# A change to a kernel

A Trainium2 kernel in raw Bass. Each change is traced through the code before it is run; then its result is given, and at the end why.

## The inputs

From the reference program:

~~~python
D_MODEL = 2048
BATCH = 1
SEQ = 256
DEPTH = 1
DEC_BATCH = 8
DEC_SEQ = 1
PAST_LEN = 2048
PAGE_SIZE = 128
D_MIX = D_MODEL
W_LRU = D_MIX // 2
W_SSD = D_MIX - W_LRU
LRU_HEADS = 16
LRU_BLOCK = W_LRU // LRU_HEADS
LRU_C = 8.0
SSD_HEAD_DIM = 64
SSD_HEADS = W_SSD // SSD_HEAD_DIM
SSD_GROUPS = 2
SSD_HPG = SSD_HEADS // SSD_GROUPS
SSD_STATE = 128
SSD_CHUNK = 128
CONV_W = 4
SSD_CONV_DIM = W_SSD + 2 * SSD_GROUPS * SSD_STATE
IN_COLS = 2 * W_LRU + W_SSD + SSD_CONV_DIM + SSD_HEADS
D_FF = 5632
N_MOD = 9
EPS = 1e-6
kernel_name = "hymba_style_rglru_ssd_macaron_decoder_step"
~~~

The reference program's inputs, by name, type and shape:

~~~text
x_prompt: float32 [1, 256, 2048]
x_sample: float32 [8, 1, 2048]
c_prompt: float32 [1, 2048]
c_sample: float32 [8, 2048]
state_lru_h: float32 [1, 8, 1024]
state_lru_conv: float32 [1, 8, 3, 1024]
state_ssm: float32 [1, 8, 16, 64, 128]
state_ssd_conv: float32 [1, 8, 3, 1536]
w_ada: float32 [1, 2048, 18432]
b_ada: float32 [1, 18432]
g_ffn1: float32 [1, 2048]
w_up1: float32 [1, 2048, 11264]
w_down1: float32 [1, 5632, 2048]
g_mix: float32 [1, 2048]
w_in: float32 [1, 2048, 4624]
lru_conv_w: float32 [1, 4, 1024]
lru_conv_b: float32 [1, 1024]
lru_wa: float32 [1, 16, 64, 64]
lru_ba: float32 [1, 1024]
lru_wi: float32 [1, 16, 64, 64]
lru_bi: float32 [1, 1024]
lru_lambda: float32 [1, 1024]
ssd_conv_w: float32 [1, 4, 1536]
ssd_conv_b: float32 [1, 1536]
ssd_dt_bias: float32 [1, 16]
ssd_A_log: float32 [1, 16]
ssd_D: float32 [1, 16]
ssd_norm_g: float32 [1, 1024]
w_out: float32 [1, 2048, 2048]
g_ffn2: float32 [1, 2048]
w_up2: float32 [1, 2048, 11264]
w_down2: float32 [1, 5632, 2048]
w_ada_f: float32 [2048, 4096]
b_ada_f: float32 [4096]
g_final: float32 [2048]
~~~

## The kernel

This version passes the check below. Parts that the changes do not touch are left out, as marked.

~~~python
from contextlib import ExitStack, contextmanager
import concourse.bass as bass
from concourse import mybir
F32 = mybir.dt.float32
F32R = mybir.dt.float32r
ALU = mybir.AluOpType
ACT = mybir.ActivationFunctionType
AX_X = mybir.AxisListType.X
P = 128
D = 2048
KD = D // P
NT = 256
NB = 8
COLS = NT + NB
FF = 5632
# ... lines 16 to 18 left out
UPS = KC // 2
DNS = KD // 2
W = 1024
KW = W // P
NHEAD = 16
NSTATE = 128
# ... lines 25 to 29 left out
PAIR = 256
# ... lines 31 to 73 left out
ROW_AT, ROW_COPIES, ROW_TILES, ROWS = packed(blocks_of_rows())
# ... lines 75 to 83 left out
class Chain:
    def __init__(self, eng, sem):
        self.eng, self.sem, self.n = eng, sem, 0
    def add(self, ins):
# ... lines 88 to 92 left out
    def link(self, ins):
        self.add(ins)
        self.wait()
# ... lines 96 to 102 left out
def build(nc, ins, outs):
    with ExitStack() as ctx:
        def sb(name, shape, dt=F32):
            return ctx.enter_context(nc.sbuf_tensor(name, shape, dt))
        def sem(name):
            return ctx.enter_context(nc.semaphore(name))
# ... lines 109 to 118 left out
        ident = sb("ident", [P, P])
        tri = sb("tri", [P, P])
        ones = sb("ones", [P, P])
# ... lines 122 to 129 left out
        ntile = sb("ntile", [P, 4, NT])
# ... lines 131 to 150 left out
            ("ada_s", [P, 2, D], F32), ("ada_sum_s", [P, 512], F32), ("ada_more", [P, 2, D], F32),
            ("rowbuf", [P, ROW_TILES, P], F32), ("xrows", [P, 2, D], F32)])
        _, _, yrows, ysrow = layout([
# ... lines 154 to 160 stand in the diff
            ("cin", [P, 2, 2, CPAD], F32), ("cfull", [P, 2, COUT], F32),
            ("cval", [P, 2, COLS], F32),
            ("xdt", [P, W], F32), ("xdec", [P, W], F32), ("btok", [P, 2, P], F32),
            ("cbm", [P, 2, P], F32), ("s0", [P, KW, P], F32), ("s0t", [P, W], F32),
            ("state", [P, 4, 4, NSTATE], F32), ("spread_b", [P, 4, NSTATE], F32),
            ("spread_c", [P, 4, NSTATE], F32), ("gates_w", [P, 2, KW, P], F32),
# ... lines 167 to 179 stand in the diff
        dexp = sumsq[0:NB, :, 0:P].rearrange("p a (b h) -> p a b h", h=NHEAD)
        outrow = xdt[:, 0:OUT_TILES * P].rearrange("p (a n) -> p a n", n=P)
        dmat = xdec[:, 0:4 * P].rearrange("p (r j n) -> p r j n", r=2, j=2)
        cexp = xdec[:, 4 * P:6 * P].rearrange("p (j n) -> p j n", j=2)
        main = ctx.enter_context(nc.psum_tensor("main", [P, 4, 512], F32))
        b4, b5, b6, b7 = (ctx.enter_context(nc.psum_tensor(f"b{n}", [P, 512], F32))
# ... lines 186 to 203 left out
        abs_ready, decl_sub, decl_ready, dexp_ready = sem("abs_ready"), sem("decl_sub"), sem("decl_ready"), sem("dexp_ready")
        samp_spread, samp_placed = sem("samp_spread"), sem("samp_placed")
        mix_init, gates_zero, gates_in = sem("mix_init"), sem("gates_zero"), sem("gates_in")
        hist_ready, captured = sem("hist_ready"), sem("captured")
# ... lines 208 to 220 stand in the diff
        z_tanh, sz_ready = sem("z_tanh"), sem("sz_ready")
        out_turned, out_rows_ready, stored = sem("out_turned"), sem("out_rows_ready"), sem("stored")
        y_turned = sem("y_turned")
        y_rows_even, y_rows_odd = sem("y_rows_even"), sem("y_rows_odd")
        h_captured, xdt_ready = sem("h_captured"), sem("xdt_ready")
# ... lines 226 to 304 left out
        def unit_source(seg, i, k, j):
            kind, _, _, per, _, _, _, what = seg
            if kind == "up":
                f, c, at = what
                col = i * (per * PAIR) + ((c * UPS + at + k) * PAIR + (0 if j < 2 else FF))
# ... lines 310 to 317 left out
            t, half = what, j // 2
            col = {"xbc": 3 * W + (2 * t + half) * PAIR, "z": 2 * W + (2 * t + half) * PAIR,
# ... lines 320 to 352 left out
        def _(sp):
            def ada_load(a, vec, k):
                if not isinstance(a, int) or a >= 2:
                    sp.wait_ge(ada_used, a - 1)
                if isinstance(vec, int) and vec >= SHF:
                    src = w_ada_f[:, k, (vec - SHF) * D:(vec - SHF + 1) * D]
                elif isinstance(vec, int):
                    src = w_ada[:, k, vec * D:(vec + 1) * D]
                else:
                    src = w_ada[:, k, bass.ds(vec * D, D)]
# ... lines 363 to 399 left out
        def _(pool):
# ... lines 401 to 414 left out
            def history(idx):
# ... lines 416 to 420 left out
                src = smallcol(name, NB * 3 * kk).rearrange("p (b w t) -> p t b w", w=3, t=kk)
                for j in range(2):
                    ins_ = pool.tensor_copy(windows(idx % 2)[:, j, :, 0:3], src[:, t + j, :, :])
                ins_.then_inc(hist_ready, 1)
            def capture(idx):
# ... lines 426 to 429 left out
                for j in range(2):
# ... lines 431 to 434 left out
                    ins_ = pool.tensor_copy(dst[:, t + j, :, :], windows(idx % 2)[:, j, :, 1:4])
# ... lines 436 to 473 left out
        def _(act):
            ch = Chain(act, act_chain)
            A = nc.scalar.activation
# ... lines 477 to 490 left out
            def ada_copy(vec):
                act.wait_ge(ada_used, vec * KD + KD)
                A(ada_sum[:, :], b4[:, :], ACT.Copy).then_inc(ada_copied, 1)
            def norm_std(n, width):
                act.wait_ge(sumsq_spread, n)
                A(rstd[:, :], b6[:, 0:COLS], ACT.Sqrt, bias=eps[:, 0:1], scale=1.0 / width).then_inc(std_ready, 1)
            def norm_hi(shift, a0, s, inserts):
                act.wait_ge(aff_ready, a0 + 1)
                A(h_hi[:, :, NT:COLS], samp[:, :, :], ACT.Copy).then_inc(hhi_ready, 1)
                for k in range(KD):
                    act.wait_ge(aff_ready, a0 + 2 + k)
                    A(h_hi[:, k, 0:NT], ntile[:, k % 4, :], ACT.Identity,
                      bias=mods[:, shift, k, 0:1]).then_inc(hhi_ready, 1)
# ... lines 504 to 509 left out
            A(cT[:, :, 0:9], small[:, 0:9 * KD].rearrange("p (r k) -> p k r", k=KD), ACT.Silu).then_inc(c_ready, 1)
            row_copies(act, False, other_rows)
            for n, name in enumerate(("ssd_dt_bias", "ssd_A_log", "ssd_D")):
                act.dma_start(heads_row[0:1, n * NHEAD:(n + 1) * NHEAD], ins[name]).then_inc(other_rows, 16)
# ... lines 514 to 517 left out
            def conv_first(idx):
# ... lines 519 to 526 left out
                A(cin[:, r, :, CW - 1:SAMP0], main[:, 2 * par:2 * par + 2, 0:NT], ACT.Copy)
                A(windows(r)[:, :, :, CW - 1], main[:, 2 * par:2 * par + 2, NT:COLS], ACT.Copy).then_inc(drained[par], 1)
# ... lines 529 to 532 left out
                for j in range(2):
                    w, b = conv_params(idx, j)
                    A(cfull[:, j, :], cin[:, r, j, 0:COUT], ACT.Identity, bias=b,
                      scale=w(0)).then_inc(conv0_ready, 1)
            def xbc_silu(idx):
# ... lines 538 to 547 stand in the diff
                    act.wait_ge(hl_ready, t // 2)
                for gt, bank in ((0, b4), (1, b7)):
                    A(th[:, gt, t % 2, :], bank[:, 0:COLS], ACT.Tanh, bias=half_b[:, gt, t:t + 1],
                      scale=0.5).then_inc(gate_taken, 1)
# ... lines 552 to 555 left out
                    act.wait_ge(st_out[n % 4], 16 * (n // 4))
                act.dma_start(state[:, n % 4, :, :], ssm_in[t][:, bs, :]).then_inc(st_in[n % 4], 16)
            def state_store(n):
                t, bs = item_place(n)
# ... lines 560 to 566 stand in the diff
            def act_tasks(kind, t, j):
                u = 4 * t + j
                if kind == "dt" and j == 3:
                    act.wait_ge(piece_used, 8 * S_DT + 8)
                    A(dtq, main[:, 0, 0:COLS], ACT.Copy).then_inc(drained[0], 1)
                    conv_first(1)
                    act.wait_ge(gates_zero, 1)
                    for gt, name in enumerate(("lru_wa", "lru_wi")):
                        for half in range(2):
                            o64 = 64 * half
                            act.dma_start(gates_w[o64:o64 + 64, gt, :, o64:o64 + 64],
                                          ins[name][0].rearrange("(t q) i j -> q i t j", q=2)[half]).then_inc(gates_in, 16)
                if kind == "xbc":
# ... lines 580 to 587 left out
                    if u == 5:
                        act.wait_ge(abs_ready, 1)
                        A(sp3[:, :], sp2[:, :], ACT.Exp, scale=-1.0)
                        A(exp_a[:, :], heads[:, 1, :], ACT.Exp).then_inc(dt_exp, 1)
                    if u == 9:
                        act.wait_ge(decl_sub, 1)
                        A(decl[:, :, :], decl[:, :, :], ACT.Exp)
                        A(tot[:, :], b7[:, 48:64], ACT.Exp)
                        A(sp4[0:NB, 0:NHEAD], dA[0:NB, 2, :], ACT.Exp).then_inc(decl_ready, 1)
                if kind in ("lru", "z"):
# ... lines 598 to 604 left out
                    if r == 2:
                        for g in range(2):
                            act.wait_ge(st_made, 1)
                            A(s0t[:, g * 512:(g + 1) * 512], (b5, b6)[g][:, :], ACT.Copy).then_inc(st_placed, 1)
                    if r == 3:
                        act.wait_ge(st_made, 2)
                        for g in range(2):
                            A(s0[:, 4 * g:4 * g + 4, :], (b5, b6)[g][:, :].rearrange("p (t n) -> p t n", n=P),
# ... lines 613 to 617 left out
                if kind == "lru":
                    if j == 1:
                        conv_first(6 + t)
                    if j >= 2:
# ... lines 622 to 638 stand in the diff
                    act.wait_ge(piece_used, 8 * S_OUT - 2)
                    for k in range(4):
                        A(h_hi[:, k, :], out_l[:, k, :], ACT.Copy).then_inc(hhi_ready, 1)
                if kind == "z" and u in Z_SLOTS:
# ... lines 643 to 645 left out
                    act.wait_ge(out_l_ready, 4)
                    if p_:
                        act.wait_ge(sz_ready, p_)
                    A(silu_g[:, :, :], main[:, 2 * par:2 * par + 2, 0:COLS], ACT.Tanh, scale=0.5).then_inc(z_tanh, 1)
                if kind == "z" and u == 7:
                    norm_std(3, W)
                    for k in range(4, KW):
                        A(h_hi[:, k, :], out_l[:, k, :], ACT.Copy).then_inc(hhi_ready, 1)
                    act.wait_ge(piece_used, 8 * S_OUT)
                    for k in range(KW):
                        act.wait_ge(aff_ready, 2 * 17 + k + 1)
                        A(h_hi[:, KW + k, :], xbc[:, k, :], ACT.Copy).then_inc(hhi_ready, 1)
                if kind == "out":
                    if u == 2:
                        act.wait_ge(out_turned, 2)
                        A(outrow[:, 0:4, :], b5[:, :].rearrange("p (a n) -> p a n", n=P), ACT.Copy)
                        A(outrow[:, 4, :], b6[:, 0:P], ACT.Copy).then_inc(out_rows_ready, 1)
# ... lines 663 to 674 left out
            for n, seg in enumerate(plan):
                kind, s_first, count, per, vec0, _, _, what = seg
                nxt = last_kind(n)
                for i, last in turns(act, seg, peel_first=n == 0, peel_last=differs(n)):
                    for k in range(per):
                        s, e_, o_, par = at_step(seg, i, k)
                        follows = nxt if last and k == per - 1 else PIECE_KIND[kind]
                        for j in range(4):
                            pieces_ahead(s, j, PIECE_KIND[kind], follows)
                            if kind == "up" and j == 1:
                                act.wait_ge(piece_used, s * 8 + 4)
                                act.wait_ge(drained[1], o_)
                                A(silu_g[:, :, :], main[:, 0:2, 0:COLS], ACT.Silu).then_inc(drained[0], 1)
# ... lines 688 to 696 left out
            for q in range(KW + 2):
                for k in (2 * q, 2 * q + 1):
                    if k < KD:
                        act.wait_ge(aff_ready, AFF_FINAL + k + 1)
                        A(ntile[:, k % 4, :], ntile[:, k % 4, :], ACT.Identity,
                          bias=mods[:, SHF, k, 0:1]).then_inc(hhi_ready, 1)
# ... lines 703 to 711 left out
        def _(dve):
            ch = Chain(dve, dve_chain)
            TT, TS, STT = dve.tensor_tensor, dve.tensor_scalar, dve.scalar_tensor_tensor
# ... lines 715 to 729 left out
            def mod_place(vec):
                dve.wait_ge(ada_turned, vec + 1)
                src = b4[:, :].rearrange("p (q j r) -> p q j r", q=4, j=4)[:, :, :, 0:9]
                dst = mods[:, bass.ds(vec, 1), :, :].rearrange("p a (j q) r -> p (a q) j r", q=4)
                bias = small[:, bass.ds(vec * KD + ROW_AT["b_ada"], KD)].rearrange(
                    "p (j q) -> p q j", q=4).unsqueeze(3).to_broadcast([P, 4, 4, 9])
                for q in range(4):
                    ins_ = TT(dst[:, q, :, :], src[:, q, :, :], bias[:, q, :, :], ALU.add)
# ... lines 738 to 805 left out
            for k in range(0, KD, 2):
# ... lines 807 to 809 left out
                else:
                    TT(sumsq[:, :, :], sumsq[:, :, :], part2[:, :, :], ALU.add).then_inc(sumsq_ready, 1)
# ... lines 812 to 815 left out
            def conv_taps(idx):
                r = idx % 2
                if 0 < idx <= 6:
                    dve.wait_ge(xbc_ready, idx)
# ... lines 820 to 832 left out
                for j in range(2):
                    tap, _ = conv_params(idx, j)
                    STT(cval[:, j, 0:NT], cin[:, r, j, 3:3 + NT], tap(3), cfull[:, j, 0:NT], ALU.mult, ALU.add)
                    win = cfull[:, j, SAMP0 - 0:SAMP0 + 4 * NB - 3:4]
                    STT(cval[:, j, NT:COLS], windows(r)[:, j, :, 3], tap(3), win,
                        ALU.mult, ALU.add).then_inc(conv_ready, 1)
            def halves(dst, src_of):
                for q in range(2):
                    last = dve.tensor_copy(dst[64 * q:64 * q + 64], src_of(q))
                return last
            def prep(c):
                dve.wait_ge(prep_turned, c + 1)
                dve.tensor_copy(btok[:, :, :], b4[:, 0:2 * P].rearrange("p (g n) -> p g n", g=2))
                TT(cbm[:, :, :], b4[:, 2 * P:4 * P].rearrange("p (g n) -> p g n", g=2),
                   tri[:, :].unsqueeze(1).to_broadcast([P, 2, P]), ALU.mult)
                for g in range(2):
                    TT(xdt[:, g * 512:(g + 1) * 512].rearrange("p (h n) -> p h n", n=64),
                       (b5, b6)[g][:, :].rearrange("p (h n) -> p h n", n=64),
                       spt[:, c * NHEAD + 8 * g:c * NHEAD + 8 * g + 8].unsqueeze(2).to_broadcast([P, 8, 64]),
                       ALU.mult).then_inc(xdt_ready, 1)
# ... lines 853 to 865 stand in the diff
                if k >= 8:
# ... lines 867 to 887 stand in the diff
                dve.wait_ge(st_prod, n + 1)
                dve.tensor_reduce(samp[:, 4 * g + i, 4 * half:4 * half + 4], prod[n % 2], AX_X, ALU.add).then_inc(st_sum, 1)
            def dve_tasks(kind, t, j, s, o_, e_):
# ... lines 891 to 893 left out
                if kind == "xbc":
                    if j in (1, 3) and u != 3:
                        conv_taps(2 * t + j // 2)
                    if u == 4:
                        dve.wait_ge(dt_turned, 1)
                        dve.wait_ge(mix_init, 1)
                        TT(spt[:, 0:32].rearrange("p (c h) -> p c h", c=2),
                           b6[:, 0:2 * P].rearrange("p (c h) -> p c h", c=2)[:, :, P - NHEAD:P],
                           heads[:, 0:1, :].to_broadcast([P, 2, NHEAD]), ALU.add)
                        TT(spt[0:NB, 32:48], b6[0:NB, 3 * P - NHEAD:3 * P], heads[0:NB, 0, :], ALU.add)
                        ch.link(TS(spt[:, 48:56], smallcol("lru_lambda", KW), -1.0, None, ALU.mult))
                        STT(sp2[:, :], spt[:, :], -1.0, spt[:, :], ALU.mult, ALU.max).then_inc(abs_ready, 1)
                    if u == 5:
                        dve.wait_ge(dt_exp, 1)
                        ch.link(TS(sp2[:, :], sp3[:, :], 2.0, None, ALU.add))
                        ch.link(dve.reciprocal(sp2[:, :], sp2[:, :]))
                        ch.link(TT(sp2[:, :], sp2[:, :], sp3[:, :], ALU.mult))
                        ch.link(TT(sp3[:, :], sp2[:, :], sp2[:, :], ALU.mult))
                        ch.link(TS(sp4[:, :], sp3[:, :], 1.0 / 17, None, ALU.mult))
                        for odd in (15, 13, 11, 9, 7, 5, 3):
                            ch.link(STT(sp4[:, :], sp4[:, :], 1.0 / odd, sp3[:, :], ALU.add, ALU.mult))
# ... lines 915 to 930 stand in the diff
                        halves(dfeat, lambda q: heads[64 * q:64 * q + 64, 2, q:NHEAD:2])
                        idb = ident[0:NB, 0:NB].unsqueeze(2).to_broadcast([NB, NB, NHEAD])
                        TT(dexp[:, 0, :, :], idb, spt[0:NB, 32:48].unsqueeze(1).to_broadcast([NB, NB, NHEAD]), ALU.mult)
                        TT(dexp[:, 1, :, :], idb, sp4[0:NB, 0:NHEAD].unsqueeze(1).to_broadcast([NB, NB, NHEAD]),
                           ALU.mult).then_inc(dexp_ready, 1)
                    if u == 10:
                        dve.wait_ge(samp_spread, 1)
                        for a, dst in ((0, dts_f), (1, dcs_f)):
                            v = b6[:, a * P:(a + 1) * P].rearrange("p (b t q) -> p t b q", b=NB, q=2)
                            last = halves(dst, lambda q: v[64 * q:64 * q + 64, :, :, q])
                        last.then_inc(samp_placed, 1)
                if kind in ("lru", "z"):
# ... lines 943 to 962 stand in the diff
                        item_y(r - 8)
                    if 4 <= r <= 11:
                        item_m(r - 4)
# ... lines 966 to 969 left out
                    if r == 14:
                        dve.wait_ge(st_made, 3)
                        dve.wait_ge(st_placed, 4)
                        ch.link(TT(s0[:, :, :], s0[:, :, :], cdf[:, :].unsqueeze(2).to_broadcast([P, KW, P]), ALU.mult))
                        TT(s0[:, 0:4, :], s0[:, 0:4, :], b5[:, :].rearrange("p (t n) -> p t n", n=P), ALU.add)
                        TT(s0[:, 4:8, :], s0[:, 4:8, :], b6[:, :].rearrange("p (t n) -> p t n", n=P),
                           ALU.add).then_inc(prep_done, 1)
                if kind == "lru" and j == 1:
                    conv_taps(6 + t)
                if (kind == "lru" and t) or kind == "z":
# ... lines 980 to 987 stand in the diff
                        h0v = smallcol("state_lru_h", NB * KW).rearrange("p (b t) -> p t b", t=KW)[:, 2 * q:2 * q + 2, :]
                        ch.link(TT(rec[:, :, NT:COLS], aa[:, :, NT:COLS], h0v, ALU.mult))
                        TT(rec[:, :, NT:COLS], rec[:, :, NT:COLS], th[:, 0, :, NT:COLS], ALU.add).then_inc(hl_ready, 1)
                        dve.wait_ge(hl_ready, q + 1)
                        dve.wait_ge(drained[1], DRAIN_GL + q + 1)
                        TT(out_l[:, 2 * q:2 * q + 2, :], gel[:, :, :], rec[:, :, :], ALU.mult).then_inc(out_l_ready, 1)
# ... lines 994 to 1006 stand in the diff
                    TT(h_lo[:, k, :], out_l[:, k, :], h_hi[:, k, :].bitcast(F32), ALU.subtract).then_inc(h_ready, 1)
                if kind == "z" and u == 7:
                    for k in range(4):
                        out_l_lo(k)
                if kind == "z" and u in Z_SLOTS:
# ... lines 1012 to 1017 left out
                    STT(silu_g[:, :, :], silu_g[:, :, :], 1.0, main[:, 2 * par:2 * par + 2, 0:COLS],
                        ALU.add, ALU.mult).then_inc(drained[par], 1)
                    dve.wait_ge(drained[par], Z_AT[p_ // 2][1 + par] + 1)
                    dve.wait_ge(y_placed, 8 + 2 * p_ + 2)
                    v = xbc[:, 2 * p_:2 * p_ + 2, 0:NT]
                    dve.tensor_copy(zs[:, 2 * p_:2 * p_ + 2, :], silu_g[:, :, NT:COLS])
                    STT(v, v, 0.5, silu_g[:, :, 0:NT], ALU.mult, ALU.mult).then_inc(sz_ready, 1)
# ... lines 1025 to 1027 left out
                if kind == "z" and u == 7:
# ... lines 1029 to 1034 left out
                    dve.tensor_reduce(sumsq[:, 0, NT:COLS], samp[:, 0:KW, :].rearrange("p t b -> p b t"),
                                      AX_X, ALU.add).then_inc(sumsq_ready, 1)
# ... lines 1037 to 1041 left out
                    for k in range(KW + 1):
# ... lines 1043 to 1045 left out
                        if k:
                            dve.wait_ge(hhi_ready, 2 * 17 + KW + k)
                            TT(h_lo[:, KW + k - 1, :], xbc[:, k - 1, :], h_hi[:, KW + k - 1, :].bitcast(F32),
                               ALU.subtract).then_inc(h_ready, 1)
# ... lines 1050 to 1128 left out
        def _(pe):
            MM = nc.tensor.matmul
# ... lines 1131 to 1134 left out
            def ada_product(vec, k, first=False):
                if first:
                    src = (ada, ada_more)[(k // 2) % 2]
                    pe.wait_ge(first_landed[k % 4], 16 * (vec * 4 + k // 4 + 1))
                else:
                    src = ada
# ... lines 1141 to 1146 left out
                for j in range(4):
                    last = MM(b4[32 * j:32 * j + 32, :], cT[:, k, :], src[:, k % 2, j * 512:(j + 1) * 512],
                              start=k == 0, stop=k == KD - 1, tile_position=(0, 32 * j))
                last.then_inc(ada_used, 1)
            def ada_turn(vec):
                pe.wait_ge(ada_copied, vec + 1)
                for q in range(4):
                    last = turn(b4[:, q * P:(q + 1) * P], ada_sum[:, q * P:(q + 1) * P])
# ... lines 1155 to 1159 left out
            def piece(s, m, kind, par, h_base=None, act_base=None, before=None, in_act=False):
# ... lines 1161 to 1167 left out
                for kk in range(PIECES[kind][m]):
# ... lines 1169 to 1174 left out
                    for half in range(wide // P):
# ... lines 1176 to 1180 left out
                        last = MM(out, wl, hi[:, k, :], start=False, stop=k == total - 1)
                last.then_inc(piece_used, 1)
            def rows_batch(b):
# ... lines 1184 to 1186 left out
                if b == 0:
                    pe.wait_ge(consts_ready, 1)
                    pe.wait_ge(c_rows, 16 * len([c for c in ROW_COPIES if c[2] < C_TILES]))
                    for tile in range(C_TILES):
                        last = turn(bank[:, tile * P:(tile + 1) * P], rowbuf[:, tile, :])
                elif b > KD // 2:
                    b -= KD // 2
                    pe.wait_ge(other_rows, OTHER_ROWS)
                    for n, tile in enumerate(range(C_TILES + 4 * (b - 1), min(C_TILES + 4 * b, ROW_TILES))):
                        rows = min(P, ROWS - tile * P)
                        last = (turn if rows == P else turn_part)(
                            bank[:, n * P:n * P + rows], rowbuf[0:rows, tile, :], *([rows] if rows < P else []))
                else:
                    pe.wait_ge(x_rows, 32)
                    k = 2 * (b - 1)
                    for kk in range(2):
                        for c in range(2):
                            last = turn(bank[:, kk * NT + c * P:kk * NT + (c + 1) * P],
                                        xrows[:, c, (k + kk) * P:(k + kk + 1) * P])
                last.then_inc(rows_turned, 1)
            rows_batch(0)
            batches = 1 + N_ROWB + KD // 2
            for k in range(KD):
# ... lines 1210 to 1212 left out
                if k == 2 + batches - 1:
                    MM(b7[:, 0:3 * NHEAD], ones[0:1, :], heads_row[0:1, :], start=True, stop=True).then_inc(heads_spread, 1)
# ... lines 1215 to 1219 left out
            def prep(c):
                cs = slice(c * P, (c + 1) * P)
                if c == 0:
                    pe.wait_ge(xbc_ready, 6)
                    pe.wait_ge(samp_placed, 1)
                else:
                    pe.wait_ge(y_placed, 8)
                    pe.wait_ge(gate_taken, 12)
                for g in range(2):
                    turn(b4[:, g * P:(g + 1) * P], xbc[:, 8 + g, cs])
                    MM(b4[:, (2 + g) * P:(3 + g) * P], xbc[:, 8 + g, cs], xbc[:, 10 + g, cs], start=True, stop=True)
                for t in range(KW):
                    last = turn((b5, b6)[t // 4][:, (t % 4) * P:(t % 4 + 1) * P], xbc[:, t, cs])
                last.then_inc(prep_turned, 1)
            def states(c):
                pe.wait_ge(prep_done, c + 1)
                pe.wait_ge(st_placed, 2 + 2 * c)
                for t in range(KW):
                    last = MM((b5, b6)[t // 4][:, (t % 4) * P:(t % 4 + 1) * P], xdec[:, t * P:(t + 1) * P],
                              btok[:, t // 4, :], start=True, stop=True)
                last.then_inc(st_made, 1)
            def states_turned():
                pe.wait_ge(prep_done, 1)
                for g in range(2):
                    last = MM((b5, b6)[g][:, :], btok[:, g, :], xdec[:, g * 512:(g + 1) * 512], start=True, stop=True)
                last.then_inc(st_made, 1)
            def bcast(k):
                c, t = k // 8, k % 8
# ... lines 1248 to 1258 stand in the diff
                              start=True, stop=True)
                last.then_inc(bc_made, 1)
            def y_item(k):
                c, t = k // 8, k % 8
                pe.wait_ge(m_ready, k + 1)
                if k:
                    pe.wait_ge(y_placed, k)
                for j in range(2):
                    h = 2 * t + j
                    last = MM(b6[64 * j:64 * j + 64, 0:P], xdt[:, 64 * h:64 * h + 64], dmat[:, k % 2, j, :],
                              start=True, stop=c == 0)
                for j in range(2 * c):
                    h = 2 * t + j
# ... lines 1272 to 1284 stand in the diff
                if t:
                    pe.wait_ge(gate_taken, 2 * t)
                if t % 2 == 0:
                    pe.wait_ge(spread_done, t + 2)
# ... lines 1289 to 1292 left out
                MM(b4[:, 0:COLS], gates_w[:, 0, t, :], cval[:, t % 2, :], start=True, stop=True)
                MM(b7[:, 0:COLS], gates_w[:, 1, t, :], cval[:, t % 2, :], start=True, stop=True).then_inc(gate_made, 1)
            def pe_tasks(kind, t, j, e_):
                u = 4 * t + j
                if kind == "xbc":
# ... lines 1298 to 1303 left out
                    if u == 7:
# ... lines 1305 to 1307 left out
                        MM(b7[:, 32:64], ones[:, :], both, start=True, stop=True).then_inc(cs_spread, 1)
# ... lines 1309 to 1312 left out
                if kind in ("lru", "z"):
# ... lines 1314 to 1328 left out
                    if r == 14:
                        states(1)
                    if 15 <= r <= 22:
# ... lines 1332 to 1338 stand in the diff
                    pe.wait_ge(captured, 10)
                    pe.wait_ge(h_captured, 4)
                    for tile in range(OUT_TILES):
                        bank = (b5, b6)[tile // 4]
                        if tile == 4:
                            pe.wait_ge(std_ready, 3)
                        last = turn(bank[:, (tile % 4) * P:(tile % 4 + 1) * P], outcol[:, tile * P:(tile + 1) * P])
                        if tile == 3 or tile == OUT_TILES - 1:
                            last.then_inc(out_turned, 1)
# ... lines 1348 to 1384 left out
            for q in range(KW):
# ... lines 1386 to 1388 left out
                for kk in range(2):
                    for c in range(2):
                        last = turn(main[:, q % 4, c * NT + kk * P:c * NT + (kk + 1) * P],
# ... lines 1392 to 1404 left out
def kernel(**inputs):
# ... lines 1406 to 1411 left out
    for name in _INS:
        a = _np.ascontiguousarray(inputs[name])
        arrays[f"in_{name}"] = a
        ins[name] = nc.dram_tensor(f"in_{name}", a.shape, _mybir.dt.from_np(a.dtype), kind="ExternalInput").ap()
# ... lines 1416 to 1420 left out
~~~

## The check

Each version is built for the chip and then run in the instruction-level simulator with its race detector on. The run must end, and the outputs must be finite and agree with the reference within bounds. A version can fail by a data race, a semaphore race, a deadlock, NaN or inf, wrong values, a read of memory that it has not written, or a refusal by the build. The simulator fills memory that was never written with NaN and refuses most reads of bytes that still belong to an earlier tile. The race detector takes semaphore waits and drains, with what follows from them, as order. Queue order serves between TensorE's matmuls and transposes, except in the row-tile case below; on another engine it does not order a compute instruction's write after an earlier compute instruction's read, whatever the distance. It also counts as data races, when nothing orders them, two engines on one PSUM bank and 32-partition quadrant, reads included; two matmuls from different row tiles of one tiling mode into one bank and quadrant; and two Pool instructions in which different Q7 cores both read or both write the same 16 partitions, the cores being counted from each operand's start partition. A wait on an engine's compute instruction covers its earlier compute instructions. Most reads of SBUF or PSUM bytes last written under another tensor's name are refused, padding included.

## Change 1, to the kernel above

~~~diff
--- before.py
+++ after.py
@@ -154,7 +154,7 @@
             ("ada_e", [P, 2, D], F32), ("ada_sum_e", [P, 512], F32),
             ("yrows", [P, 2, D], F32), ("ysrow", [P, P], F32)])
         (xbc, out_l, cin, cfull, cval, xdt, xdec, btok, cbm, s0, s0t, state, spread_b, spread_c,
-         gates_w, th, rec, dA, spt, sp2, sp3, sp4, lam2, half_b, exp_a, cst, decl, tot, cdf, dfeat,
+         gates_w, th, rec, dA, spt, sp2, sp3, sp4, lam2, half_b, exp_a, ncst, decl, tot, cdf, dfeat,
          dts_f, dcs_f, xsdt, zs) = layout([
             ("xbc", [P, KX, COLS], F32),
             ("out_l", [P, KW, COLS], F32),
@@ -167,13 +167,13 @@
             ("th", [P, 2, 2, COLS], F32), ("rec", [P, 2, COLS], F32),
             ("dA", [P, 3, NHEAD], F32), ("spt", [P, 56], F32),
             ("sp2", [P, 56], F32), ("sp3", [P, 56], F32), ("sp4", [P, 56], F32),
-            ("lam2", [P, KW], F32), ("half_b", [P, 2, KW], F32), ("exp_a", [P, NHEAD], F32),
-            ("cst", [P, 2, NHEAD], F32), ("decl", [P, 2, NHEAD], F32), ("tot", [P, NHEAD], F32),
+            ("lam2", [P, 2, KW], F32), ("half_b", [P, 2, KW], F32), ("exp_a", [P, NHEAD], F32),
+            ("ncst", [P, 2, NHEAD], F32), ("decl", [P, 2, NHEAD], F32), ("tot", [P, NHEAD], F32),
             ("cdf", [P, KW], F32), ("dfeat", [P, KW], F32),
             ("dts_f", [P, KW, NB], F32), ("dcs_f", [P, KW, NB], F32), ("xsdt", [P, KW, NB], F32),
             ("zs", [P, KW, NB], F32)])
-        diag, prod_even = (ntile[:, 2 * a:2 * a + 2, :].rearrange("p a n -> p (a n)")
-                      .rearrange("p (b n) -> p b n", n=NSTATE) for a in (0, 1))
+        prod_even = (ntile[:, 2:4, :].rearrange("p a n -> p (a n)")
+                     .rearrange("p (b n) -> p b n", n=NSTATE))
         prod = [prod_even, part2.rearrange("p a n -> p (a n)")[:, 0:512].rearrange("p (b n) -> p b n", n=NSTATE)]
         gel, aa = silu_g, part
         dtq = part2[:, 0, :]
@@ -208,13 +208,13 @@
         conv0_ready, conv_ready, xbc_ready = sem("conv0_ready"), sem("conv_ready"), sem("xbc_ready")
         prep_turned, prep_done = sem("prep_turned"), sem("prep_done")
         st_made, st_placed = sem("st_made"), sem("st_placed")
-        bc_made, d_ready, e_ready, cexp_raw, m_ready = (sem(n) for n in (
-            "bc_made", "d_ready", "e_ready", "cexp_raw", "m_ready"))
+        bc_made, e_ready, cexp_raw, m_ready = (sem(n) for n in (
+            "bc_made", "e_ready", "cexp_raw", "m_ready"))
         y_made, y_placed = sem("y_made"), sem("y_placed")
         gate_made, gate_taken, decay_tanh, decay_ready, sqrt_ready, hl_ready, out_l_ready, ix_ready = (
             sem(n) for n in ("gate_made", "gate_taken", "decay_tanh", "decay_ready", "sqrt_ready",
                              "hl_ready", "out_l_ready", "ix_ready"))
-        diag_ready, diag_spread, spread_done = sem("diag_ready"), sem("diag_spread"), sem("spread_done")
+        col_spread, spread_done = sem("col_spread"), sem("spread_done")
         st_in = [sem(f"st_in{i}") for i in range(4)]
         st_out = [sem(f"st_out{i}") for i in range(4)]
         st_new, st_prod, st_sum = sem("st_new"), sem("st_prod"), sem("st_sum")
@@ -538,10 +538,14 @@
                 act.wait_ge(conv_ready, 2 * (idx + 1))
                 A(xbc[:, 2 * idx:2 * idx + 2, :], cval[:, :, :], ACT.Silu).then_inc(xbc_ready, 1)
             def item_exp(k):
-                act.wait_ge(d_ready, k + 1)
+                c, t = k // 8, k % 8
+                act.wait_ge(bc_made, k + 1)
                 if k >= 8:
                     A(cexp, b5[:, 0:2 * P].rearrange("p (j n) -> p j n", j=2), ACT.Exp).then_inc(cexp_raw, 1)
-                A(dmat[:, k % 2, :, :], dmat[:, k % 2, :, :], ACT.Exp).then_inc(e_ready, 1)
+                for j in range(2):
+                    ins_ = A(dmat[:, k % 2, j, :], b5[:, j * P:(j + 1) * P], ACT.Exp,
+                             bias=ncst[:, c, 2 * t + j:2 * t + j + 1])
+                ins_.then_inc(e_ready, 1)
             def gate_tanh(t):
                 act.wait_ge(gate_made, t + 1)
                 if t % 2 == 0 and t:
@@ -560,7 +564,7 @@
                 act.wait_ge(st_new, n + 1)
                 act.dma_start(ssm_out[t][:, bs, :], state[:, n % 4, :, :]).then_inc(st_out[n % 4], 16)
             def spread_copy(n, dst):
-                act.wait_ge(diag_spread, n + 1)
+                act.wait_ge(col_spread, n + 1)
                 if n >= 2:
                     act.wait_ge(st_prod, 4 * (n // 2))
                 A(dst.rearrange("p b n -> p (b n)"), b7[:, :], ACT.Copy).then_inc(spread_done, 1)
@@ -622,17 +626,23 @@
                         gate_tanh(2 * t + j - 2)
                     if j == 3:
                         act.wait_ge(gate_taken, 4 * (t + 1))
+                        if t:
+                            act.wait_ge(hl_ready, t)
                         for h in range(2):
-                            A(th[:, 0, h, :], th[:, 0, h, :], ACT.Tanh, bias=lam2[:, 2 * t + h:2 * t + h + 1],
-                              scale=lam2[:, 2 * t + h:2 * t + h + 1]).then_inc(decay_tanh, 1)
+                            by = lam2[:, 1, 2 * t + h:2 * t + h + 1]
+                            A(aa[:, h, :], th[:, 0, h, :], ACT.Exp, bias=by, scale=by).then_inc(decay_ready, 1)
+                        for h in range(2):
+                            by = lam2[:, 0, 2 * t + h:2 * t + h + 1]
+                            act.wait_ge(decay_ready, 2 * t + h + 1)
+                            A(th[:, 0, h, :], th[:, 0, h, :], ACT.Tanh, bias=by, scale=by).then_inc(decay_tanh, 1)
                 if (kind == "lru" and j == 0 and t) or (kind == "z" and u == 0):
                     q = t - 1 if kind == "lru" else 3
                     act.wait_ge(piece_used, 8 * (S_LRU + q) + 8)
                     if q:
                         act.wait_ge(out_l_ready, q)
                     A(gel[:, :, :], main[:, 2:4, 0:COLS], ACT.Gelu_apprx_tanh).then_inc(drained[1], 1)
-                    act.wait_ge(decay_ready, q + 1)
-                    A(th[:, 0, :, :], th[:, 0, :, :], ACT.Sqrt).then_inc(sqrt_ready, 1)
+                    act.wait_ge(decay_tanh, 2 * (q + 1))
+                    A(th[:, 0, :, :], th[:, 0, :, :], ACT.Sqrt, scale=0.25).then_inc(sqrt_ready, 1)
                 if kind == "lru" and j < 2:
                     spread_copy(2 * t + j, (spread_b, spread_c)[j][:, :, :])
                 if kind == "z" and u == 7:
@@ -853,13 +863,6 @@
                 dve.wait_ge(xdt_ready, 2 * c + 2)
                 TT(xdec[:, :].rearrange("p (h n) -> p h n", n=64), xdt[:, :].rearrange("p (h n) -> p h n", n=64),
                    decl[:, c, :].unsqueeze(2).to_broadcast([P, NHEAD, 64]), ALU.mult).then_inc(prep_done, 1)
-            def item_decay(k):
-                c, t = k // 8, k % 8
-                dve.wait_ge(bc_made, k + 1)
-                for j in range(2):
-                    ins_ = TS(dmat[:, k % 2, j, :], b5[:, j * P:(j + 1) * P],
-                              cst[:, c, 2 * t + j:2 * t + j + 1], 0.0, ALU.subtract, ALU.min)
-                ins_.then_inc(d_ready, 1)
             def item_m(k):
                 c, t = k // 8, k % 8
                 g = t // 4
@@ -867,21 +870,13 @@
                     dve.wait_ge(cexp_raw, k - 7)
                     TT(cexp, cexp, xbc[:, 10 + g, c * P:(c + 1) * P].unsqueeze(1).to_broadcast([P, 2, P]), ALU.mult)
                 dve.wait_ge(e_ready, k + 1)
-                TT(dmat[:, k % 2, :, :], dmat[:, k % 2, :, :],
-                   cbm[:, g, :].unsqueeze(1).to_broadcast([P, 2, P]), ALU.mult).then_inc(m_ready, 1)
+                STT(dmat[:, k % 2, :, :], dmat[:, k % 2, :, :], 1.0,
+                    cbm[:, g, :].unsqueeze(1).to_broadcast([P, 2, P]), ALU.min, ALU.mult).then_inc(m_ready, 1)
             def item_y(k):
                 c, t = k // 8, k % 8
                 dve.wait_ge(y_made, k + 1)
                 v = xbc[:, t, c * P:(c + 1) * P]
                 STT(v, v, dfeat[:, t:t + 1], b6[:, 0:P], ALU.mult, ALU.add).then_inc(y_placed, 1)
-            def make_diag(n):
-                q, cc = n // 2, n % 2
-                g, half = q // 2, q % 2
-                if n:
-                    dve.wait_ge(diag_spread, n)
-                src = xbc[:, 8 + 2 * cc + g, NT + 4 * half:NT + 4 * half + 4]
-                TT(diag, ident[:, :].unsqueeze(1).to_broadcast([P, 4, P]),
-                   src.unsqueeze(2).to_broadcast([P, 4, P]), ALU.mult).then_inc(diag_ready, 1)
             def sum_item(n):
                 q, i = n // 4, n % 4
                 g, half = q // 2, q % 2
@@ -915,16 +910,17 @@
                         ch.link(STT(sp4[:, :], sp4[:, :], 1.0, sp2[:, :], ALU.add, ALU.mult))
                         ch.link(TS(spt[:, :], spt[:, :], 0.0, None, ALU.max))
                         ch.link(STT(spt[:, :], sp4[:, :], 2.0, spt[:, :], ALU.mult, ALU.add))
-                        TS(lam2[:, :], spt[:, 48:56], 2.0, None, ALU.mult)
+                        TS(lam2[:, 0, :], spt[:, 48:56], 2.0, None, ALU.mult)
+                        TS(lam2[:, 1, :], spt[:, 48:56], -4.0, None, ALU.mult)
                         TS(half_b[:, 0, :], smallcol("lru_ba", KW), 0.5, None, ALU.mult)
                         TS(half_b[:, 1, :], smallcol("lru_bi", KW), 0.5, None, ALU.mult)
                         STT(dA[:, :, :], spt[:, 0:48].rearrange("p (c h) -> p c h", c=3), -1.0,
                             exp_a[:, :].unsqueeze(1).to_broadcast([P, 3, NHEAD]), ALU.mult, ALU.mult).then_inc(dA_ready, 1)
                     if u == 8:
                         dve.wait_ge(cs_spread, 1)
-                        ch.link(dve.tensor_copy(cst[:, :, :], b7[:, 0:32].rearrange("p (c h) -> p c h", c=2)))
-                        TT(decl[:, :, :], b7[:, 32:64].rearrange("p (c h) -> p c h", c=2), cst[:, :, :],
-                           ALU.subtract).then_inc(decl_sub, 1)
+                        ch.link(TS(ncst[:, :, :], b7[:, 0:32].rearrange("p (c h) -> p c h", c=2), -1.0, None, ALU.mult))
+                        TT(decl[:, :, :], b7[:, 32:64].rearrange("p (c h) -> p c h", c=2), ncst[:, :, :],
+                           ALU.add).then_inc(decl_sub, 1)
                     if u == 9:
                         dve.wait_ge(decl_ready, 1)
                         halves(cdf, lambda q: tot[64 * q:64 * q + 64, q:NHEAD:2])
@@ -943,20 +939,10 @@
                     r = u + (16 if kind == "z" else 0)
                     if r == 0:
                         dve.wait_ge(xbc_ready, 6)
-                        make_diag(0)
                         dve.wait_ge(samp_placed, 1)
                         TT(xsdt[:, :, :], xbc[:, 0:KW, NT:COLS], dts_f[:, :, :], ALU.mult).then_inc(samp_placed, 1)
-                        make_diag(1)
                     if r == 1:
                         prep(0)
-                    if kind == "lru" and j == 3 and t < 3:
-                        make_diag(2 * t + 2)
-                    if kind == "lru" and j == 0 and t:
-                        make_diag(2 * t + 1)
-                    if 4 <= r <= 11:
-                        item_decay(r - 4)
-                    if 15 <= r <= 22:
-                        item_decay(r - 7)
                     if 5 <= r <= 12:
                         item_y(r - 5)
                     if 16 <= r <= 23:
@@ -980,8 +966,10 @@
                     q = t - 1 if kind == "lru" else 3
                     if j == 1 and (kind == "lru" or t == 0):
                         dve.wait_ge(sqrt_ready, q + 1)
-                        ch.link(TT(th[:, 0, :, :], th[:, 0, :, :], rec[:, :, :], ALU.mult))
+                        ch.link(STT(th[:, 0, :, :], aa[:, :, :], 1.0, th[:, 0, :, :], ALU.add, ALU.mult))
                         ch.link(TT(th[:, 0, :, :], th[:, 0, :, :], th[:, 1, :, :], ALU.mult))
+                        if q:
+                            dve.wait_ge(h_captured, q)
                         for h in range(2):
                             ch.add(dve.tensor_tensor_scan(rec[:, h, 0:NT], aa[:, h, 0:NT], th[:, 0, h, 0:NT],
                                                           0.0, ALU.mult, ALU.add))
@@ -994,13 +982,7 @@
                 if kind == "lru" and u or kind == "z" and u == 0:
                     sum_item(u - 1 if kind == "lru" else 15)
                 if kind == "lru" and j == 3:
-                    dve.wait_ge(decay_tanh, 2 * t + 2)
-                    if t:
-                        dve.wait_ge(h_captured, t)
-                        dve.wait_ge(out_l_ready, t)
-                    ch.link(TS(rec[:, :, :], th[:, 0, :, :], 1.0, None, ALU.add))
-                    ch.link(dve.reciprocal(rec[:, :, :], rec[:, :, :]))
-                    TS(aa[:, :, :], rec[:, :, :], 2.0, -1.0, ALU.mult, ALU.add).then_inc(decay_ready, 1)
+                    dve.wait_ge(gate_taken, 4 * (t + 1))
                     STT(th[:, 1, :, :], th[:, 1, :, :], 1.0, cval[:, :, :], ALU.add, ALU.mult).then_inc(ix_ready, 1)
                 def out_l_lo(k):
                     dve.wait_ge(hhi_ready, 2 * 17 + k + 1)
@@ -1248,11 +1230,9 @@
                 if k == 0:
                     pe.wait_ge(st_placed, 4)
                 else:
-                    pe.wait_ge(d_ready, k)
+                    pe.wait_ge(e_ready, k)
                 if k == 8:
                     pe.wait_ge(prep_done, 3)
-                if k > 8:
-                    pe.wait_ge(cexp_raw, k - 8)
                 for j in range(2):
                     h = 2 * t + j
                     last = MM(b5[:, j * P:(j + 1) * P], dA[:, c, h:h + 1].to_broadcast([P, P]), tri[:, :],
@@ -1272,13 +1252,20 @@
                     last = MM(b6[64 * j:64 * j + 64, 0:P], s0t[:, 64 * h:64 * h + 64], cexp[:, j, :],
                               start=False, stop=True)
                 last.then_inc(y_made, 1)
-            def diag_sum(n):
-                pe.wait_ge(diag_ready, n + 1)
-                if n:
+            def col_rows(n):
+                q, cc = n // 2, n % 2
+                g, half = q // 2, q % 2
+                if n == 0:
+                    pe.wait_ge(xbc_ready, 6)
+                else:
                     pe.wait_ge(spread_done, n)
                 if n % 2 == 0 and n:
                     pe.wait_ge(gate_taken, 2 * n)
-                MM(b7[:, :], ones[:, :], diag.rearrange("p b n -> p (b n)"), start=True, stop=True).then_inc(diag_spread, 1)
+                for i in range(4):
+                    col = NT + 4 * half + i
+                    last = MM(b7[:, i * P:(i + 1) * P], xbc[:, 8 + 2 * cc + g, col:col + 1].to_broadcast([P, P]),
+                              ident[:, :], start=True, stop=True)
+                last.then_inc(col_spread, 1)
             def gates(t):
                 pe.wait_ge(gates_in, 64)
                 pe.wait_ge(conv_ready, 12 + 2 * (t // 2) + 2)
@@ -1332,7 +1319,7 @@
                         bcast(r - 7)
                 if kind == "lru":
                     if j < 2:
-                        diag_sum(2 * t + j)
+                        col_rows(2 * t + j)
                     else:
                         gates(2 * t + j - 2)
                 if kind == "out" and u == 1:
~~~

### Trace

1. The hunks, in order.
- `cst` becomes `ncst`, [P,2,16]. `lam2` grows from [P,KW] to [P,2,KW], 32 bytes more per partition. `diag` (ntile 0:2) goes and `prod_even` keeps ntile 2:4.
- Semaphores `d_ready`, `diag_ready` and `diag_spread` go, and `col_spread` comes.
- `item_exp`: ScalarE reads b5 directly with bias `ncst`, writes `dmat` and waits `bc_made`.
- `spread_copy` waits `col_spread`.
- LRU on ScalarE: Exp into `aa`, then Tanh in place on `th[0]`; Sqrt gets scale 0.25. `decay_ready` now counts 2 per t.
- `item_decay` and `make_diag` are removed. `item_m` becomes min 1.0, then mult.
- `lam2[:,1]` = -4·sp. `ncst` is the negated cumulative sum, and `decl` uses add.
- VectorE drops the diag and decay calls. The scan part uses `(aa+1)*th` and waits `h_captured`. j == 3 waits `gate_taken`.
- PE: `bcast` waits `e_ready`. `col_rows` writes b7 with four matmuls.

2. Is `ncst` written before ScalarE reads it? VectorE writes it at u == 8 with `ch.link(...)`, then increments `decl_sub`. ScalarE runs `act.wait_ge(decl_sub, 1)` at u == 9, before any item at r >= 4. The [P,1] fp32 bias is legal. `decl` = b7[32:64] + (-cs), the same value as before.

3. `dmat` write after read. `item_exp(k)` overwrites slot k%2, last read by PE `y_item(k-2)`. VectorE formerly stood between them. For k=2, VectorE collects `y_made` 1 at r=5 through `item_y(0)`, while `item_decay(2)` sat at r=6, as `bcast(2)` does by that schedule. The early PE call lines are left out. If `y_item(0)` precedes `bcast(2)` on PE, as the r=5 collection implies, `bc_made` 3 covers it, because MATMULs complete in program order. k=0 overwrites `xdec`: `bcast(0)` waits `st_placed` 4, after the states matmuls. k=8 follows `states(1)` at r=14, with `bcast(8)` at r=15 after `prep_done` 3.

4. `cexp` has one buffer. `item_exp(9)` writes it after `bc_made` 10, and `y_item(8)` reads it. The printed tail puts `if 15 <= r <= 22:` / `bcast(r - 7)` last in that group, followed only by `col_rows` and `gates`. So `y_item(8)`, collected by VectorE at r=16, has to be issued earlier in r=16 than `bcast(9)`. `bc_made` 10 covers it. VectorE's in-place multiply of `cexp` is covered by `m_ready` 9, for which `y_item(8)` waits.

5. b5 reuse. `bcast(k)` waits `e_ready` k, incremented by the last ScalarE read of b5 for k-1. The `cexp` read is an earlier ScalarE instruction, so dropping `cexp_raw` loses nothing. `prep(1)` on PE writes b5 after `y_placed` 8, which follows `m_ready` 8 and `e_ready` 8. VectorE no longer reads b5 in the items, so no two-engine read of the bank arises there. Could `e_ready` close a cycle? `item_exp(k-1)` needs only `bc_made` k, from `bcast(k-1)`, which is earlier on PE. No cycle shows.

6. Exponent range. The old code clamped `cs[n]-cs[p]` at 0 before Exp. Now Exp sees positive values where n < p, and `STT(..., 1.0, cbm, ALU.min, ALU.mult)` clamps afterwards. Finite case: n=0, p=127 gives a large value, min gives 1, and `cbm` holds 0 there through `tri`. Where n >= p the exponent is at most 0, so the weight is unchanged up to rounding. Overflow case: a sum of |dA| over 127 positions above about 88 gives +inf in `dmat`, then min(inf, 1) = 1 and 1·0 = 0. No NaN is formed and no output sees it. The intermediate itself may be infinite; the ranges of `ssd_A_log` and `ssd_dt_bias` are not shown. This stays open as a risk.

7. LRU algebra. With T = tanh(2sp(1+th)), a = exp(-4sp(1+th)) = (1-T)/(1+T). The old factor was sqrt(T)/(1+T). The new one is (a+1)·sqrt(T/4) = 2/(1+T)·sqrt(T)/2, the same. `lam2[:,0]` = 2sp and `lam2[:,1]` = -4sp match their use as both bias and scale.

8. Order in that block. t=0: Exp h=0 and h=1 raise `decay_ready` to 1 and 2, and Tanh waits 1, then 2, so each read of `th[0,h]` ends before its overwrite. t=3 uses 7 and 8. `gate_taken` 4(t+1) matches two gates × two tiles per t. Sqrt waits `decay_tanh` 2(q+1). For `aa`, t=1 waits `hl_ready` 1, incremented after the scans and after the sample product read `aa`. It is posted at lru t=1, j=1, before j=3. For t=0, ScalarE has already waited on VectorE and PE work much later than the earlier use of `part`.

9. `rec`: removed waits were `decay_tanh`, `h_captured` t and `out_l_ready` t. The scan now writes `rec` at q after `dve.wait_ge(h_captured, q)`. The VectorE `out_l` read of `rec` from q-1 needs order too: ScalarE waits `out_l_ready` q before Gelu and Sqrt, and VectorE waits `sqrt_ready` q+1, so the order holds transitively. For q=3 at z u=1 the counts are 3, 3 and 4. The j == 3 STT touches only `th[1]` and `cval`; `gate_taken` orders it after the gate tanh writes. Pool's capture of `rec` still completes before the overwrite.

10. `col_rows`: the stationary operand is an xbc column broadcast to [P,P], moving `ident`. out[m,n] = x[n], as ones × diag gave. Columns for n=0 are NT..NT+3, for n=7 tile 11 with NT+4..NT+7, matching the removed `src`. Four [P,128] writes fill b7 exactly; each `start=True` clears bits only, not finished data. The broadcast stationary form already exists in `bcast`.

11. b7 before `col_rows(0)`: the last readers are VectorE at u=8 and ScalarE's `tot` at u=9. `xbc_ready` 6 comes after `conv_taps(5)` at u=11, so it follows `tot` on ScalarE, which itself waited `decl_sub`. n=1 waits `spread_done` 1; n=2 also `gate_taken` 4; n=6 `gate_taken` 12. `gates(0)` waits `spread_done` 2. The sample columns of tiles 8..11 are not rewritten by item_y or the z block.

12. Weighing. No lost wait turned into an unordered pair on the printed lines. The riskiest new access is ScalarE's write of `dmat` and `cexp`, closed by `act.wait_ge(bc_made, k + 1)` over the earlier PE reads. The remaining danger is an infinite intermediate from the unclamped Exp, which `ALU.min` turns into 1 before the mask. The forecast is a pass, with NaN or inf on the way as the main alternative.

Verdict before the run: it passes the check (chance of passing: 60 in 100).

### Result

The version produced NaN or inf.

~~~text
NonfiniteError: dt.float32@b5_set+128:[[512, 128], [1, 128]]_acted has 1361 nonfinite elements, 8.306884765625%
~~~

## Trying a fix

Step 6's overflow case: `b5_set+128` with pattern `[[512, 128], [1, 128]]` is the Exp at j = 1 in `item_exp`, and its 1361 nonfinite elements of 16384 are refused before `ALU.min` runs. The clamp must come before Exp; a ScalarE Relu supplies it.

~~~diff
--- before.py
+++ after.py
@@ -155,5 +155,5 @@
             ("yrows", [P, 2, D], F32), ("ysrow", [P, P], F32)])
         (xbc, out_l, cin, cfull, cval, xdt, xdec, btok, cbm, s0, s0t, state, spread_b, spread_c,
-         gates_w, th, rec, dA, spt, sp2, sp3, sp4, lam2, half_b, exp_a, ncst, decl, tot, cdf, dfeat,
+         gates_w, th, rec, dA, spt, sp2, sp3, sp4, lam2, half_b, exp_a, cst, decl, tot, cdf, dfeat,
          dts_f, dcs_f, xsdt, zs) = layout([
             ("xbc", [P, KX, COLS], F32),
@@ -169,5 +169,5 @@
             ("sp2", [P, 56], F32), ("sp3", [P, 56], F32), ("sp4", [P, 56], F32),
             ("lam2", [P, 2, KW], F32), ("half_b", [P, 2, KW], F32), ("exp_a", [P, NHEAD], F32),
-            ("ncst", [P, 2, NHEAD], F32), ("decl", [P, 2, NHEAD], F32), ("tot", [P, NHEAD], F32),
+            ("cst", [P, 2, NHEAD], F32), ("decl", [P, 2, NHEAD], F32), ("tot", [P, NHEAD], F32),
             ("cdf", [P, KW], F32), ("dfeat", [P, KW], F32),
             ("dts_f", [P, KW, NB], F32), ("dcs_f", [P, KW, NB], F32), ("xsdt", [P, KW, NB], F32),
@@ -209,6 +209,6 @@
         prep_turned, prep_done = sem("prep_turned"), sem("prep_done")
         st_made, st_placed = sem("st_made"), sem("st_placed")
-        bc_made, e_ready, cexp_raw, m_ready = (sem(n) for n in (
-            "bc_made", "e_ready", "cexp_raw", "m_ready"))
+        bc_made, d_ready, e_ready, cexp_raw, m_ready = (sem(n) for n in (
+            "bc_made", "d_ready", "e_ready", "cexp_raw", "m_ready"))
         y_made, y_placed = sem("y_made"), sem("y_placed")
         gate_made, gate_taken, decay_tanh, decay_ready, sqrt_ready, hl_ready, out_l_ready, ix_ready = (
@@ -544,7 +544,9 @@
                     A(cexp, b5[:, 0:2 * P].rearrange("p (j n) -> p j n", j=2), ACT.Exp).then_inc(cexp_raw, 1)
                 for j in range(2):
-                    ins_ = A(dmat[:, k % 2, j, :], b5[:, j * P:(j + 1) * P], ACT.Exp,
-                             bias=ncst[:, c, 2 * t + j:2 * t + j + 1])
-                ins_.then_inc(e_ready, 1)
+                    ins_ = A(dmat[:, k % 2, j, :], b5[:, j * P:(j + 1) * P], ACT.Relu,
+                             bias=cst[:, c, 2 * t + j:2 * t + j + 1], scale=-1.0)
+                ins_.then_inc(d_ready, 1)
+                act.wait_ge(d_ready, k + 1)
+                A(dmat[:, k % 2, :, :], dmat[:, k % 2, :, :], ACT.Exp, scale=-1.0).then_inc(e_ready, 1)
             def gate_tanh(t):
                 act.wait_ge(gate_made, t + 1)
@@ -919,7 +921,7 @@
                     if u == 8:
                         dve.wait_ge(cs_spread, 1)
-                        ch.link(TS(ncst[:, :, :], b7[:, 0:32].rearrange("p (c h) -> p c h", c=2), -1.0, None, ALU.mult))
-                        TT(decl[:, :, :], b7[:, 32:64].rearrange("p (c h) -> p c h", c=2), ncst[:, :, :],
-                           ALU.add).then_inc(decl_sub, 1)
+                        ch.link(dve.tensor_copy(cst[:, :, :], b7[:, 0:32].rearrange("p (c h) -> p c h", c=2)))
+                        TT(decl[:, :, :], b7[:, 32:64].rearrange("p (c h) -> p c h", c=2), cst[:, :, :],
+                           ALU.subtract).then_inc(decl_sub, 1)
                     if u == 9:
                         dve.wait_ge(decl_ready, 1)
~~~

Relu gives max(cs[p]-cs[n], 0), so Exp with scale -1 stays at or below 1, and no VectorE pass returns. `d_ready` orders the two ScalarE passes and `e_ready` still follows every b5 read. `cst` takes the same bytes as `ncst`, and the semaphore adds no cycle. The remaining risk is a race or a wrong value that the first stop hid, chiefly around `dmat`, `rec` and `aa`, where the waits changed. Chance of passing: 80 in 100.

The patched version passed the check.

The run confirms that clamping with Relu before Exp removes the infinity and that no second fault shows on this input; the patched version was not run on a chip. The patch cures the fault. It gives up the one-pass Exp from b5 and the negated `ncst`, adding a ScalarE pass and a `d_ready` wait. `ALU.min` in `item_m` is now redundant but harmless. The LRU Exp needs no clamp: its exponent is at most 0.

## Why change 1 failed

The check lists NaN or inf as a failure of its own, and it applies to the result of the activation itself, not only to the outputs. Before the change, `item_decay` protected these lines: `ALU.subtract, ALU.min` with 0.0 bounded each exponent of `dmat` at 0 before Exp.

On a chip the result is likely unharmed (not run): min(inf, 1) is 1, and the mask in `cbm` multiplies those entries by 0.

The trace in hindsight. Step 6 reached the fault, but argued from the outputs, "no output sees it", and left the rest open because the input ranges were not shown. Step 12 turned that into a pass with the remark that `ALU.min` makes the infinity 1.

The printed code leaned the other way. The new exponent can be the sum of |dA| over up to 127 positions, so an average near 0.7 per position is enough to overflow. `dA` is minus softplus times an exponential of `ssd_A_log`, and nothing printed bounds it that low. The exact ranges were not available, but the unbounded exponent should have outweighed the masking argument. The pass of the patched version bears out the ordering argued in steps 3 to 5 and the algebra of step 7, both of which it keeps.

To carry over. When a clamp before an Exp is moved behind it, bound the largest raw exponent over masked entries too, here the decay summed over the whole chunk. A later min and mask may save the output but not a check that rejects inf on the way.
